# A change to a kernel

A Trainium2 kernel in raw Bass. Each change is traced through the code before it is run; then its result is given, and at the end why.

## The inputs

From the reference program:

~~~python
D_MODEL = 1024
BATCH = 1
SEQ = 256
DEPTH = 2
N_META = 16
ATT_BLOCK = 128
ATT_HEADS = 16
ATT_HEAD_DIM = 64
DN_HEADS = 8
DN_HEAD_DIM = 128
DN_CONV = 4
DN_CHUNK = 64
FFN_DIM = 2816
FFN_CONV = 3
N_ATTN_LAYERS = (DEPTH + 1) // 2
N_DN_LAYERS = DEPTH // 2
ATT_HD = ATT_HEADS * ATT_HEAD_DIM
DN_HD = DN_HEADS * DN_HEAD_DIM
ATT_IN = 4 * ATT_HD + ATT_HEADS
DN_IN = 4 * DN_HD + 2 * DN_HEADS
EPS = 1e-6
NEG = -1e30
N_A = DEPTH // 2
N_B = DEPTH - N_A
H_A = 16
NOPE_A = 64
ROPE_A = 32
V_A = 64
Q_LORA = 768
KV_LORA = 256
WIDTH_A = H_A * V_A
QBLOCK = 128
H_B = 16
HD_B = 64
WIDTH_B = H_B * HD_B
MOBA_BLOCK = 256
MOBA_TOPK = 3
QCHUNK = 8
THETA = 10000.0
LN_EPS = 1e-5
RMS_EPS = 1e-6
ALPHA = (2 * DEPTH) ** 0.25
BETA = (8 * DEPTH) ** (-0.25)
_drawn_inputs = setup_inputs
def setup_inputs(seed=0):
    out = dict(first_inputs(seed))
    for name, value in second_inputs(seed + 1).items():
        if name != "x":
            out[name + "_2"] = value
    return out
def setup_inputs(seed=0):
    import zlib
    import numpy as np
    out = dict(_drawn_inputs(seed))
    spreads = {}
    factors = {'mla_q_norm_2': 8.0, 'mla_kv_norm_2': 8.0}
    for name, (base, spread) in spreads.items():
        noise = np.random.default_rng([zlib.crc32(name.encode()), seed]).standard_normal(out[name].shape)
        drawn = base * np.exp(spread * noise) if base else spread * noise
        out[name] = __import__('jax').numpy.asarray(drawn.astype(out[name].dtype))
    for name, factor in factors.items():
        out[name] = (out[name] * factor).astype(out[name].dtype)
    return out
~~~

## The kernel

This version passes the check below. Parts that the changes do not touch are left out, as marked.

~~~python
from contextlib import ExitStack
import numpy as np
import concourse.bass as bass
from concourse import mybir
F32 = mybir.dt.float32
F32R = mybir.dt.float32r
ALU = mybir.AluOpType
ACT = mybir.ActivationFunctionType
AX = mybir.AxisListType.X
P = 128
D = 1024
KT = D // P
# ... lines 13 to 33 left out
def tables():
# ... lines 35 to 38 left out
    def rot(dim, copies):
# ... lines 40 to 43 left out
        return np.kron(np.eye(copies), m)
# ... lines 45 to 108 left out
class Steps:
# ... lines 110 to 117 left out
    def loop(self, start, stop, per, body):
        before = self.base + self.n
        with self.eng.Fori(start, stop) as i:
            self.base, self.n = (i - start) * per + before, 0
            body(i)
            assert self.n == per, (self.n, per)
        self.base, self.n = 0, before + (stop - start) * per
def wait(eng, sem, value):
    if not isinstance(value, int) or value > 0:
        eng.wait_ge(sem, value)
def build(nc, x, table, params, w, out, upto=99):
# ... lines 129 to 135 left out
    with ctx:
# ... lines 137 to 140 left out
        bank = [ctx.enter_context(nc.psum_tensor(f"bank{i}", [P, 512], F32)) for i in range(8)]
# ... lines 142 to 182 left out
        loaded = [sem(f"chunk{i}_loaded") for i in range(4)]
        hi_done, lo_done, chunk_used = sem("hi_done"), sem("lo_done"), sem("chunk_used")
        xt_ready, xh_ready, x_ready, ones_ready = sem("xt_ready"), sem("xh_ready"), sem("x_ready"), sem("ones_ready")
        act_step, dve_step, pool_step = sem("act_step"), sem("dve_step"), sem("pool_step")
# ... lines 187 to 195 left out
        q_n, k_n = put("q_n", [T]), put("k_n", [T])
        q_rp, k_rp = put("q_rp", [T], 64), put("k_rp", [T], 64)
        rp_raw = put("rp_raw", [T], 64)
# ... lines 199 to 211 left out
        q_copied, k_copied = sem("q_copied"), sem("k_copied")
        q_side, k_side = sem("q_side"), sem("k_side")
        qk_root = sem("qk_root")
        q_ready, k_ready, v_ready, gate_ready, th_ready = (sem(n) for n in (
            "q_ready", "k_ready", "v_ready", "gate_ready", "th_ready"))
# ... lines 217 to 267 left out
        def chunk(name, u, q):
            return u * 4 + (4 * unit0[name] + q)
        def chunk_width(name, q):
            return CHUNKS[KIND[name]][q]
        def split_hi(act, name, u, q):
            n, wd = chunk(name, u, q), chunk_width(name, q)
            act.wait_ge(loaded[q], u * 16 + 16 * (unit0[name] + 1))
            if unit0[name] or not isinstance(u, int) or u:
                act.wait_ge(chunk_used, n - 3)
            nc.scalar.activation(w_hi[:, q, 0:wd], raw[:, q, 0:wd], ACT.Copy).then_inc(hi_done, 1)
        def split_lo(dve, name, u, q):
            n, wd = chunk(name, u, q), chunk_width(name, q)
# ... lines 280 to 286 left out
        def weights_here(pe, name, u, q):
            pe.wait_ge(lo_done, chunk(name, u, q) + 1)
        def product(dst, q, w0, src, k, cols, first, last, m_cols=P):
            c0, c1 = cols
            hi, lo = w_hi[:, q, w0:w0 + m_cols], w_lo[:, q, w0:w0 + m_cols]
            nc.tensor.matmul(dst, hi, src[0][:, k, c0:c1], start=first, stop=False)
            nc.tensor.matmul(dst, hi, src[1][:, k, c0:c1], start=False, stop=False)
            return nc.tensor.matmul(dst, lo, src[0][:, k, c0:c1], start=False, stop=last)
        @block.sync
        def _(sp):
# ... lines 297 to 299 left out
            for name, kind, n in STREAM:
                def load(u):
                    w0 = 0
                    for q in range(4):
                        wd = chunk_width(name, q)
                        if unit0[name] or not isinstance(u, int) or u:
                            sp.wait_ge(lo_done, chunk(name, u, q) - 3)
# ... lines 307 to 326 left out
        def square(act, src, name, j, cols):
            n = sq0[name] + j
            wait(act, sq_used, n - 1)
# ... lines 330 to 340 left out
        def rms_root(act, name, count, cols, dst, where=7, e="rms"):
            act.wait_ge(sq_used, sq0[name] + dict(REDUCE)[name])
            nc.scalar.activation(dst[:, cols[0]:cols[1]], bank[where][:, cols[0]:cols[1]], ACT.Sqrt,
                                 bias=eps[e], scale=1.0 / count).then_inc(root_done, 1)
        def invert_root(dve, st, name, cols, src, dst):
            dve.wait_ge(root_done, root_no[name])
            st(nc.vector.reciprocal(dst[:, cols[0]:cols[1]], src[:, cols[0]:cols[1]]))
# ... lines 348 to 361 left out
        def x_split_act(act, src, cols, base, ready):
            for j in range(KT):
                act.wait_ge(ready[0], ready[1] + j + 1)
                nc.scalar.activation(x_hi[:, j, cols[0]:cols[1]], src[:, j, cols[0]:cols[1]], ACT.Copy).then_inc(xh_ready, 1)
# ... lines 366 to 390 left out
        def out_pe(pe, wname, norm, src, src_tiles, cols, first_wait, mean=False):
# ... lines 392 to 394 left out
            def tile(j, jr):
# ... lines 396 to 398 left out
                for q in (range(4) if down else (jr % 4,)):
# ... lines 400 to 405 left out
                    mm.then_inc(chunk_used, 1)
# ... lines 407 to 430 left out
        def out_tile_done(wname, j):
            if KIND[wname] == "down":
                return chunk(wname, j, 3) + 1
            return chunk(wname, j // 4, j % 4) + 1 if isinstance(j, int) else chunk(wname, 0, 0) + j + 1
# ... lines 435 to 445 left out
        def out_act(act, wname, norm, cols):
# ... lines 447 to 449 left out
            def tile(j, r):
                if KIND[wname] == "down":
                    split(j)
                act.wait_ge(chunk_used, out_tile_done(wname, j))
                nc.scalar.activation(m[:, j, c0:c1], bank[b_out + r][:, c0:c1], ACT.Copy).then_inc(m_ready, 1)
                n = j + sq0[norm]
                wait(act, sq_used, n - 1)
# ... lines 457 to 480 left out
        def ln_dve(dve, st, wname, n_ln):
            split = out_splits(dve, split_lo, wname)
            c0, c1 = META, T
            for j in range(KT):
                dve.wait_ge(chunk_used, out_tile_done(wname, j))
# ... lines 486 to 496 left out
            dve.wait_ge(m_ready, MB_LN[n_ln] + KT)
            g0 = (n_ln - 1) * KT
            for j in range(KT):
                st(nc.vector.scalar_tensor_tensor(m[:, j, c0:c1], m[:, j, c0:c1], pr("ln_g")[:, g0 + j:g0 + j + 1],
                                                  rstd[:, c0:c1], ALU.mult, ALU.mult))
            st.settle()
            for j in range(KT):
                nc.vector.tensor_scalar(h[:, j, c0:c1], m[:, j, c0:c1], pr("ln_b")[:, g0 + j:g0 + j + 1], None,
                                        ALU.add).then_inc(h_ready, 1)
        MB_LN = {1: 4 * KT, 2: 5 * KT}
        def ln_act(act, wname, n_ln):
            c0, c1 = META, T
            split = out_splits(act, split_hi, wname)
            for j in range(KT):
                split(j)
            for j in range(KT):
                act.wait_ge(m_ready, MB_LN[n_ln] + j + 1)
                square(act, m[:, j, c0:c1], f"var{n_ln}", j, (c0, c1))
            rms_root(act, f"var{n_ln}", D, (c0, c1), root, e="ln")
        SCALE = {0: 0.125, 1: 96 ** -0.5, 2: 0.125}
        def blocks(f):
            return BLK_A if f == 0 else BLK_B
        def span(f):
            return (0, T) if f == 0 else (META, T)
        def s_cols(f):
            at, res = 0, []
            for q0, q1 in blocks(f):
                n = q1 - blocks(f)[0][0]
                res.append((at, at + n))
                at += n
            return res
# ... lines 528 to 534 stand in the diff
            g = p + 8 * f
            cols = c0, c1 = span(f)
            src = {s: (q, 0, x_op, 0, KT) for q, s in enumerate("qkvg")}
# ... lines 538 to 554 stand in the diff
                mm = feature("k", bank[1][:, 0:c1 - c0])
                if f != 1:
                    mm.then_inc(chunk_used, 1)
            def sides():
                n = c1 - c0
                if f != 1:
                    pe.wait_ge(q_copied, g + 1)
                k_seen = g + 1 if f == 0 else p + 9
                if f == 0:
                    nc.tensor.matmul(bank[0][:, 0:n], head_ones, q_sq[:, 0:n], start=True, stop=True).then_inc(q_side, 1)
                    pe.wait_ge(k_copied, k_seen)
                    nc.tensor.matmul(bank[1][:, 0:n], head_ones, k_sq[:, 0:n], start=True, stop=True).then_inc(k_side, 1)
                elif f == 1:
                    nc.tensor.matmul(bank[0][0:64, 256:512], tb("rot32"), rp_raw[:, 0:n], start=True, stop=True).then_inc(q_side, 1)
                else:
                    nc.tensor.matmul(bank[0][:, 0:n], tb("rot64"), q_raw[:, 0:n], start=True, stop=True).then_inc(q_side, 1)
                    pe.wait_ge(k_copied, k_seen)
                    nc.tensor.matmul(bank[1][:, 0:n], tb("rot64"), k_raw[:, 0:n], start=True, stop=True).then_inc(k_side, 1)
            def values():
                wait(pe, v_ready, g)
                q, w0, op, t0, n = src["v"]
                weights_here(pe, name, p, q)
                for b, (b0, b1) in enumerate(blocks(f)):
                    if f == 1 and b == 1:
                        pe.wait_ge(q_copied, g + 1)
                    dst = bank[2][:, b * P:(b + 1) * P]
                    for k in range(n):
                        hi, lo = (t_[:, t0 + k, b0:b0 + P] for t_ in op)
                        wk = slice(w0 + k * P, w0 + (k + 1) * P)
                        nc.tensor.matmul(dst, hi, w_hi[:, q, wk], start=k == 0, stop=False)
# ... lines 585 to 594 stand in the diff
            pe.wait_ge(q_ready, g + 1)
            pe.wait_ge(k_ready, g + 1)
            wait(pe, o_taken, g)
            wait(pe, pt_taken, 2 * g)
            for hh in range(2):
                dst = bank[5 - hh]
                r = slice(64 * hh, 64 * hh + 64)
                for (q0, q1), (s0, s1) in zip(blocks(f), s_cols(f)):
                    n = s1 - s0
                    mm = nc.tensor.matmul(dst[:, s0:s1], q_n[r, q0 - c0:q0 - c0 + P], k_n[r, 0:n],
                                          start=True, stop=f == 2)
                    if f == 0:
                        mm = nc.tensor.matmul(dst[:, s0:s1], ones_r[:], rows_a[:, p * 2 + hh, 0:n],
                                              start=False, stop=True)
                    if f == 1:
                        r2 = slice(32 * hh, 32 * hh + 32)
                        mm = nc.tensor.matmul(dst[0:q1 - q0, s0:s1], q_rp[r2, q0 - c0:q1 - c0], k_rp[r2, 0:n],
                                              start=False, stop=True)
                mm.then_inc(s_done, 1)
        def pe_transposes(pe, f, p):
            g = p + 8 * f
            sc = s_cols(f)
            for hh in range(2):
                pe.wait_ge(p_ready, 2 * g + hh + 1)
                dst = (bank[6], bank[4])[hh]
                if f == 0:
                    lay = [(1, META, META + P, 0), (2, META, META + P, P), (2, META + P, T, 2 * P)]
                else:
                    lay = [(0, 0, P, 0), (1, 0, P, P), (1, P, 2 * P, 2 * P)]
                for b, k0, k1, at in lay:
                    mm = nc.tensor.transpose(dst[0:P, at:at + P], p_e[0:P, hh, sc[b][0] + k0:sc[b][0] + k1], ident)
                if f == 0:
                    for b in (1, 2):
                        mm = nc.tensor.transpose(bank[7][0:META, 256 * hh + (b - 1) * P:256 * hh + b * P],
                                                 p_e[0:P, hh, sc[b][0]:sc[b][0] + META], ident)
                    mm = nc.tensor.transpose(dst[0:META, 384:384 + META], p_e[0:META, hh, 0:META], ident[0:META, 0:META])
                mm.then_inc(pt_done, 1)
        def pe_outputs(pe, f, p):
            g = p + 8 * f
            pe.wait_ge(v_ready, g + 1)
            pe.wait_ge(pt_taken, 2 * g + 2)
            for hh in range(2):
                dst = bank[5][64 * hh:64 * hh + 64]
                vr = slice(64 * hh, 64 * hh + 64)
                if f == 0:
                    nc.tensor.matmul(dst[:, 0:T], v_s[0:META, 0, vr], pt0[:, hh, :], start=True, stop=False)
                    nc.tensor.matmul(dst[:, META:T], v_s[:, 1, vr], pt[:, hh, 0:256], start=False, stop=False)
                    mm = nc.tensor.matmul(dst[:, META + P:T], v_s[:, 2, vr], pt[:, hh, 256:384], start=False, stop=True)
                else:
                    nc.tensor.matmul(dst[:, 0:256], v_s[:, 0, vr], pt[:, hh, 0:256], start=True, stop=False)
                    mm = nc.tensor.matmul(dst[:, 128:256], v_s[:, 1, vr], pt[:, hh, 256:384], start=False, stop=True)
            mm.then_inc(o_done, 1)
        def attention_pe(pe, f):
            def aw(pe_, k):
                if f == 1 and k == 0:
                    pe_.wait_ge(lat_ready, KT)
                elif f == 2:
# ... lines 652 to 670 stand in the diff
            if f == 0:
                pe.wait_ge(rows_ready, 1)
            elif f == 1:
                pe.wait_ge(kr_ready, 1)
            step(1)
            with pe.Fori(2, PAIRS) as p:
                step(p)
            pe_scores(pe, f, PAIRS - 1)
            pe_transposes(pe, f, PAIRS - 1)
            pe_outputs(pe, f, PAIRS - 1)
        X_BASE = {"pre0": 0, "pre1": 8, "pre2": 16, "pre3": 24, "post3": 32, "ln1": 40}
        def small_pe(pe, name, dst, width):
            for q in range(4):
                weights_here(pe, name, 0, q)
                for t_ in range(2):
                    k = 2 * q + t_
                    pe.wait_ge(x_ready, {"w_forget": X_BASE["pre0"], "w_beta_a": X_BASE["pre2"],
                                         "w_k_rope": X_BASE["post3"]}[name] + k + 1)
                    mm = product(dst, q, t_ * width, x_op, k, (META, T) if name == "w_k_rope" else (0, T),
                                 k == 0, k == KT - 1)
                mm.then_inc(chunk_used, 1)
        def small_splits(eng, split, name):
            f_ = following(name, 0)
            for q in range(4):
                split(eng, *f_, q)
# ... lines 696 to 711 stand in the diff
                    st(nc.scalar.activation(q_raw[:, 0:n], bank[0][:, 0:n], ACT.Copy))
# ... lines 713 to 718 stand in the diff
                    nc.scalar.activation(k_sq[:, 0:n], bank[1][:, 0:n], ACT.Square).then_inc(k_copied, 1)
                else:
                    nc.scalar.activation(k_raw[:, 0:n], bank[1][:, 0:n], ACT.Copy).then_inc(k_copied, 1)
            def roots(p):
                if f == 0:
                    g = p
                    act.wait_ge(q_side, g + 1)
                    wait(act, q_ready, g)
                    nc.scalar.activation(q_sq[:, 0:n], bank[0][:, 0:n], ACT.Sqrt, bias=eps["rms"], scale=1.0 / 64).then_inc(qk_root, 1)
                    act.wait_ge(k_side, g + 1)
                    wait(act, k_ready, g)
                    nc.scalar.activation(k_sq[:, 0:n], bank[1][:, 0:n], ACT.Sqrt, bias=eps["rms"], scale=1.0 / 64).then_inc(qk_root, 1)
            def exps(p):
                g = p + 8 * f
                for hh in range(2):
                    act.wait_ge(max_ready, 2 * g + hh + 1)
                    bl = list(enumerate(zip(blocks(f), s_cols(f))))
                    for b, ((q0, q1), (s0, s1)) in bl:
                        r = slice(0, q1 - q0)
                        ins = nc.scalar.activation(p_e[r, hh, s0:s1], s_m[r, hh, s0:s1], ACT.Exp, bias=mx[r, hh, b:b + 1],
                                                   scale=SCALE[f], accum_out=rs[r, hh, b:b + 1])
                        if b == len(bl) - 1:
                            ins.then_inc(exp_done, 1)
                        else:
                            st(ins)
            def pt_copies(p):
                g = p + 8 * f
                for hh in range(2):
                    act.wait_ge(pt_done, 2 * g + hh + 1)
                    src = (bank[6], bank[4])[hh]
                    if f == 0:
                        nc.scalar.activation(pt0[:, hh, 0:META], src[0:META, 384:384 + META], ACT.Copy)
                        if hh:
                            nc.scalar.activation(pt0[:, :, META:T], bank[7][0:META, :].rearrange("p (h t) -> p h t", h=2),
                                                 ACT.Copy)
                    nc.scalar.activation(pt[:, hh, :], src[:, 0:384], ACT.Copy).then_inc(pt_taken, 1)
            def value_copy(p):
                g = p + 8 * f
                act.wait_ge(chunk_used, projected(f, p, "v"))
                if not (isinstance(p, int) and p == 0):
                    act.wait_ge(o_done, g)
                if f == 0:
                    nc.scalar.activation(v_s[0:META, 0, :], bank[2][0:META, 0:P], ACT.Copy)
                    nc.scalar.activation(v_s[:, 1:3, :], bank[2][:, P:3 * P], ACT.Copy).then_inc(v_ready, 1)
                else:
                    nc.scalar.activation(v_s[:, 0:2, :], bank[2][:, 0:2 * P], ACT.Copy).then_inc(v_ready, 1)
                act.wait_ge(chunk_used, projected(f, p, "g"))
                wait(act, gate_ready, g)
                nc.scalar.activation(th[:, 0:n], bank[3][:, 0:n], ACT.Tanh, scale=0.5).then_inc(th_ready, 1)
# ... lines 768 to 777 stand in the diff
                act.wait_ge(z_known, 1)
                st(nc.scalar.activation(sp_a[0:16], sp_c[0:16], ACT.Abs))
                st.settle()
                st(nc.scalar.activation(sp_b[0:16], sp_a[0:16], ACT.Exp, scale=-1.0))
# ... lines 782 to 794 stand in the diff
            step(1)
            per = 2 * nb + (2 if f == 0 else 1 if f == 1 else 0)
            st.loop(2, PAIRS - 1, per, step)
            step(PAIRS - 1)
            exps(PAIRS - 1)
            pt_copies(PAIRS - 1)
        def attention_dve(dve, st, f):
            c0, c1 = span(f)
            n = c1 - c0
            sc = s_cols(f)
            mask = tb("mask_a") if f == 0 else tb("mask_b")
            def maxima(p):
                g = p + 8 * f
                for hh in range(2):
                    dve.wait_ge(s_done, 2 * g + hh + 1)
                    src = bank[5 - hh]
                    if f == 0:
                        r = slice(0, META)
                        st(nc.vector.tensor_tensor(s_m[r, hh, 0:META], src[r, 0:META], mask[r, 0:META], ALU.add))
                        lo = META
                    else:
                        lo = 0
                    hi = sc[-1][1]
                    nc.vector.tensor_tensor(s_m[:, hh, lo:hi], src[:, lo:hi], mask[:, lo:hi], ALU.add).then_inc(s_taken, 1)
                for hh in range(2):
                    dve.wait_ge(s_taken, 2 * g + hh + 1)
                    for b, ((q0, q1), (s0, s1)) in enumerate(zip(blocks(f), sc)):
                        r = slice(0, q1 - q0)
                        st(nc.vector.tensor_reduce(mx[r, hh, b:b + 1], s_m[r, hh, s0:s1], AX, ALU.max, negate=True))
                st.settle()
                for hh in range(2):
                    nc.vector.tensor_scalar(mx[:, hh, :], mx[:, hh, :], SCALE[f], None, ALU.mult).then_inc(max_ready, 1)
            def norm(p, which):
                g = p + 8 * f
                raw, t_, dst, side, ready, bk = {
                    "q": (q_raw, q_sq, q_n, q_side, q_ready, 0), "k": (k_raw, k_sq, k_n, k_side, k_ready, 1)}[which]
                if which == "q":
                    wait(dve, k_ready, g)
                elif f == 0:
                    dve.wait_ge(q_ready, g + 1)
                if f == 0:
                    dve.wait_ge(qk_root, 2 * g + (1 if which == "q" else 2))
                    st(nc.vector.reciprocal(t_sin[:, 0:n], t_[:, 0:n]))
                    st.settle()
                    gain = pr("q_gain" if which == "q" else "k_gain")
                    nc.vector.scalar_tensor_tensor(dst[:, 0:n], raw[:, 0:n], gain, t_sin[:, 0:n], ALU.mult,
                                                   ALU.mult).then_inc(ready, 1)
                    return
                if f == 1:
                    if which == "k":
                        return
                    raw, dst, src, rr = rp_raw, q_rp, bank[0][0:64, 256:512], slice(0, 64)
# ... lines 847 to 852 left out
                st(nc.vector.tensor_tensor(dst[rr, 0:n], raw[rr, 0:n], cos, ALU.mult))
                st.settle()
                nc.vector.tensor_tensor(dst[rr, 0:n], dst[rr, 0:n], t_sin[rr, 0:n], ALU.add).then_inc(ready, 1)
            def norm_k(p):
                if f == 2:
# ... lines 858 to 860 left out
                    st(nc.vector.tensor_tensor(k_n[:, 0:n], k_raw[:, 0:n], tb("cos64"), ALU.mult))
                    st.settle()
                    nc.vector.tensor_tensor(k_n[:, 0:n], k_n[:, 0:n], t_sin[:, 0:n], ALU.add).then_inc(k_ready, 1)
                else:
                    norm(p, "k")
            def probs(p):
                g = p + 8 * f
                for hh in range(2):
                    dve.wait_ge(exp_done, 2 * g + hh + 1)
                    st(nc.vector.reciprocal(ri[:, hh, :], rs[:, hh, :]))
                    st.settle()
                    for b, ((q0, q1), (s0, s1)) in enumerate(zip(blocks(f), sc)):
                        r = slice(0, q1 - q0)
                        ins = nc.vector.tensor_scalar(p_e[r, hh, s0:s1], p_e[r, hh, s0:s1], ri[r, hh, b:b + 1], None, ALU.mult)
                        if b == len(sc) - 1:
                            ins.then_inc(p_ready, 1)
            def outputs(p):
                g = p + 8 * f
                dve.wait_ge(o_done, g + 1)
                wait(dve, o_ready, g)
                st(nc.vector.scalar_tensor_tensor(o_tmp[:, 0:n], bank[5][:, 0:n], 0.5, gate[:, 0:n], ALU.mult, ALU.mult))
                nc.vector.scalar_tensor_tensor(o_hi[:, p, c0:c1], bank[5][:, 0:n], 0.5, gate[:, 0:n],
                                               ALU.mult, ALU.mult).then_inc(o_taken, 1)
            def outputs_lo(p):
                g = p + 8 * f
                dve.wait_ge(o_taken, g + 1)
                nc.vector.tensor_tensor(o_lo[:, p, c0:c1], o_tmp[:, 0:n], o_hi[:, p, c0:c1].bitcast(F32),
                                        ALU.subtract).then_inc(o_ready, 1)
            def gates(p):
                g = p + 8 * f
                dve.wait_ge(th_ready, g + 1)
                wait(dve, o_taken, g)
                if f == 0:
                    nc.vector.tensor_scalar(gate[:, 0:n], th[:, 0:n], 1.0, None, ALU.add).then_inc(gate_ready, 1)
                else:
                    nc.vector.scalar_tensor_tensor(gate[:, 0:n], th[:, 0:n], 1.0, bank[3][:, 0:n], ALU.add,
                                                   ALU.mult).then_inc(gate_ready, 1)
# ... lines 898 to 907 stand in the diff
                z = sp_c[0:16]
                dve.wait_ge(ln_done, 1)
                dve.wait_ge(z_known, 1)
                st(nc.vector.scalar_tensor_tensor(sp_b[0:16], z, 0.0, sp_a[0:16], ALU.min, ALU.subtract))
                st.settle()
                st(nc.vector.tensor_tensor_scan(z, one_row[0:16, 0:T], sp_b[0:16], 0.0, ALU.mult, ALU.add))
                st.settle()
                st(nc.vector.memset(c_2[:], 0.0))
                st(nc.vector.tensor_scalar(sp_b[0:16], z, -8.0, None, ALU.mult))
                st.settle()
                st(nc.vector.tensor_scalar(rows_a[0:16, 0, :], z, -8.0, None, ALU.mult))
                st.settle()
                st(nc.vector.tensor_copy(c_2[0:16], rows_a[0:16, 0, :].bitcast(F32)))
                st(nc.vector.tensor_tensor(c_2[32:48], sp_b[0:16], rows_a[0:16, 0, :].bitcast(F32), ALU.subtract))
                st.settle()
                nc.vector.tensor_tensor(rows_a[:], c_2[:].unsqueeze(1).to_broadcast([P, 16, T]),
                                        tb("own_head_a").unsqueeze(2).to_broadcast([P, 16, T]),
                                        ALU.mult).then_inc(rows_ready, 1)
# ... lines 926 to 936 stand in the diff
                splits(p, (3,))
            per = 1 + (2 if f == 0 else 0) + 2 * len(sc) + 2 + {0: 2, 1: 2, 2: 4}[f]
            step(1)
            st.loop(2, PAIRS - 1, per, step)
            step(PAIRS - 1)
            maxima(PAIRS - 1)
            probs(PAIRS - 1)
            outputs(PAIRS - 1)
            outputs_lo(PAIRS - 1)
        one_row = sb("one_row", [T], 64)
        bg_split = sem("bg_split")
        def ffn_span(f):
            return (0, T) if f == 0 else (META - CONV_PAST, T)
        def ffn_pe(pe, f):
            cols = c0, c1 = ffn_span(f)
            name = f"w_up{f}"
            def unit(u):
                for r in range(2):
                    g = u * 2 + (r + FT * f)
                    if not (isinstance(u, int) and u == 0 and f == 0):
                        pe.wait_ge(conv_done, g - 1)
                    for half in range(2):
                        q = 2 * r + half
                        weights_here(pe, name, u, q)
                        for k in range(KT):
                            if isinstance(u, int) and u == 0 and q == 0:
                                pe.wait_ge(x_ready, X_BASE[f"pre{2 * f + 1}"] + k + 1)
                            mm = product(bank[q][:, c0:c1], q, k * P, x_op, k, cols, k == 0, k == KT - 1)
                        mm.then_inc(chunk_used, 1)
            unit(0)
# ... lines 967 to 974 left out
        def ffn_act(act, st, f):
            c0, c1 = ffn_span(f)
            o0 = 0 if f == 0 else META
            def taps(u, r):
                g = u * 2 + (r + FT * f)
                for half, y in ((0, g_y), (1, u_y)):
                    act.wait_ge(chunk_used, chunk(f"w_up{f}", u, 2 * r + half) + 1)
                    if half == 0 and not (isinstance(u, int) and u == 0 and f == 0):
                        act.wait_ge(prod_ready, g - 1)
                    nc.scalar.activation(y[:, r, o0:T], bank[2 * r + half][:, o0:T], ACT.Copy,
                                         scale=conv_w(f, u * 2 + r, half, 2)).then_inc(tap_ready, 1)
            def rest(u, r):
# ... lines 987 to 991 left out
                nc.scalar.activation(hid_op[0][:, u * 2 + r, o0:T], hid[:, r, o0:T], ACT.Copy).then_inc(hid_hi_ready, 1)
# ... lines 993 to 1043 left out
        def dn_pe(pe):
            def feature(d, which):
                weights_here(pe, "w_dn", d, which)
                for k in range(KT):
                    mm = product(bank[which][:, 0:T], which, k * P, x_op, k, (0, T), k == 0, k == KT - 1)
                mm.then_inc(chunk_used, 1)
            def prepare(d):
# ... lines 1051 to 1053 left out
                wait(pe, dn["kt_out"], 3 * d)
                wait(pe, dn["at"], d)
                wait(pe, dn["qk"], d)
# ... lines 1057 to 1072 left out
            def step(d):
                first = isinstance(d, int) and d == 0
                for which, b in ((0, 0), (1, 1), (2, 2)):
                    if which < 2:
                        wait(pe, dn["root"], 2 * d + which - 1 if not first else 0)
                    else:
                        wait(pe, dn["conv"], 3 * d if not first else 0)
                    feature(d, which)
# ... lines 1081 to 1089 left out
                feature(d, 3)
# ... lines 1091 to 1104 left out
            def level(lv):
                def x_of(hd):
# ... lines 1107 to 1110 left out
                    wait(pe, dn["x_out"], g - 1)
# ... lines 1112 to 1115 left out
                def update(hd):
                    g = lv * DNH + hd
                    pe.wait_ge(dn["x_out"], g + 1)
                    wait(pe, dn["d"], g - 1)
# ... lines 1120 to 1132 left out
            for c in range(NC):
                cc = slice(c * C, (c + 1) * C)
                def first_half(hd):
                    g = c * DNH + hd
                    if c:
                        pe.wait_ge(dn["s_new"], g - DNH + 1)
                        wait(pe, dn["r"], g - 1 - DNH)
                        nc.tensor.matmul(bank[hd % 2][0:C, 0:P], kn_all[:, hd, cc], s_t[:, hd, :], start=True,
                                         stop=True).then_inc(dn["ks"], 1)
                def second_half(hd):
# ... lines 1143 to 1150 left out
                    wait(pe, dn["u_out"], g - 1)
                    nc.tensor.matmul(bank[2 + hd % 2][0:C, 0:P], d_tr[:, hd, cc], rhs, start=True, stop=True).then_inc(dn["u"], 1)
                def third(hd):
                    g = c * DNH + hd
                    pe.wait_ge(dn["u_out"], g + 1)
                    wait(pe, dn["o_out"], g - 1)
# ... lines 1157 to 1160 left out
                    if c < NC - 1:
                        wait(pe, dn["s_new"], g - 1)
# ... lines 1163 to 1171 left out
            for hd in range(DNH):
                pe.wait_ge(dn["osq"], hd + 1)
                wait(pe, dn["oroot"], hd - 1)
# ... lines 1175 to 1178 left out
        def dn_conv_w(d, which, tap):
            cw = pr("dn_conv").rearrange("p (h a t) -> p h a t", h=DNH, a=3)
            return cw[:, d, which, tap:tap + 1]
        def dn_act(act, st):
            bb = slice(32, 40)
            small_splits(act, split_hi, "w_beta_a")
            act.wait_ge(chunk_used, chunk("w_beta_a", 0, 3) + 1)
# ... lines 1186 to 1194 left out
            def tap(d, which, y):
                act.wait_ge(chunk_used, chunk("w_dn", d, which) + 1)
                nc.scalar.activation(y[:, 0:T], bank[which][:, 0:T], ACT.Copy, scale=dn_conv_w(d, which, 3)).then_inc(dn["tap"], 1)
            def silu_sq(d, which, y, s):
                act.wait_ge(dn["conv"], 3 * d + which + 1)
# ... lines 1200 to 1202 left out
            def main(d):
                first = isinstance(d, int) and d == 0
                wait(act, dn["st"], 2 * d if not first else 0)
# ... lines 1206 to 1209 left out
                wait(act, dn["v_st"], d)
# ... lines 1211 to 1216 left out
            def roots(d):
                for which, s in ((0, q_sq), (1, k_sq)):
                    act.wait_ge(dn["ssq"], 2 * d + which + 1)
                    nc.scalar.activation(s[:, 0:T], bank[which][:, 0:T], ACT.Sqrt, bias=eps["rms"]).then_inc(dn["root"], 1)
            def out_gate(d):
                act.wait_ge(chunk_used, chunk("w_dn", d, 3) + 1)
                nc.scalar.activation(o_gate[:, d, :], bank[3][:, 0:T], ACT.Silu).then_inc(dn["gate"], 1)
            def prep(d):
                act.wait_ge(dn["row"], d + 1)
                wait(act, dn["qd"], d)
# ... lines 1227 to 1229 left out
                for c in range(NC):
                    nc.scalar.activation(vb_all[:, d, c, :], bank[5][0:C, c * P:(c + 1) * P], ACT.Copy,
                                         scale=bg_t[:, c, bass.ds(d, 1)]).then_inc(dn["vt_out"], 1)
                act.wait_ge(dn["erow"], d + 1)
                st(nc.scalar.activation(g_last[:, d, :], e_row[:].rearrange("p (c t) -> p c t", c=NC)[:, :, C - 1],
                                        ACT.Copy))
# ... lines 1236 to 1239 left out
                for c in range(NC):
                    nc.scalar.activation(kd_all[:, d, c, :], bank[4][0:C, c * P:(c + 1) * P], ACT.Copy,
                                         scale=dec[:, (c + 1) * C - 1:(c + 1) * C]).then_inc(dn["kt_out"], 1)
            def splits(d, qs):
                for q in qs:
                    split_hi(act, *following("w_dn", d), q)
            main(0)
            splits(0, (0, 1))
            roots(0)
            value(0)
            splits(0, (2,))
            out_gate(0)
            splits(0, (3,))
            act.wait_ge(dn["bgt"], 1)
            nc.scalar.activation(bg_t[:], bank[5][0:C, 0:NC * 64], ACT.Copy).then_inc(dn["bgt_out"], 1)
            act.wait_ge(dn["bgt_out"], 1)
            nc.scalar.activation(eg_t[:], bg_t[:, :, 32:40], ACT.Exp).then_inc(dn["eg"], 1)
            def step(d):
                main(d)
                splits(d, (0, 1))
                prep(d - 1)
                value(d)
                splits(d, (2,))
                roots(d)
                out_gate(d)
                splits(d, (3,))
# ... lines 1266 to 1269 left out
            def level(lv):
                for hd in range(DNH):
                    g = lv * DNH + hd
                    act.wait_ge(dn["x"], g + 1)
                    wait(act, dn["dd"], g - 1)
                    nc.scalar.activation(x_st[:, hd % 2, :], bank[hd % 2][0:C, 0:TP], ACT.Copy).then_inc(dn["x_out"], 1)
# ... lines 1276 to 1278 left out
            for c in range(NC):
                for hd in range(DNH + 1):
                    if hd < DNH:
# ... lines 1282 to 1286 left out
                        nc.scalar.activation(u_st[:, hd % 2, :], bank[2 + hd % 2][0:C, 0:P], ACT.Copy).then_inc(dn["u_out"], 1)
                    if hd:
                        g = c * DNH + hd - 1
                        act.wait_ge(dn["o"], g + 1)
                        nc.scalar.activation(o_raw[:, hd - 1, c * C:(c + 1) * C], bank[4 + (hd - 1) % 2][:, 0:C],
                                             ACT.Copy).then_inc(dn["o_out"], 1)
            for hd in range(DNH):
                act.wait_ge(dn["o_out"], 2 * DNH + hd + 1)
                wait(act, dn["osum"], hd - 1)
# ... lines 1296 to 1300 left out
        def o_root(act, hd):
            act.wait_ge(dn["osum"], hd + 1)
            wait(act, dn["ot"], hd - 1)
            dst = (root, root2)[hd % 2]
            nc.scalar.activation(dst[:], bank[6 + hd % 2][:, 0:T], ACT.Sqrt, bias=eps["rms"],
                                 scale=1.0 / P).then_inc(dn["oroot"], 1)
        def dn_dve(dve, st):
            bb = slice(32, 40)
            small_splits(dve, split_lo, "w_beta_a")
            dve.wait_ge(chunk_used, chunk("w_beta_a", 0, 3) + 1)
# ... lines 1311 to 1324 left out
            def conv(d, which, y):
                dve.wait_ge(dn["tap"], 3 * d + which + 1)
                for back in (1, 2, 3):
                    ins = nc.vector.scalar_tensor_tensor(y[:, back:T], bank[which][:, 0:T - back], dn_conv_w(d, which, 3 - back),
# ... lines 1329 to 1334 left out
            def norms(d):
                for which, (y, s, dst, scale) in enumerate(((q_y, q_sq, q_st, P ** -0.5), (k_y, k_sq, k_st, 1.0))):
                    dve.wait_ge(dn["root"], 2 * d + which + 1)
                    wait(dve, dn["st"], 2 * d + which)
                    st(nc.vector.reciprocal(t_sin[:, 0:T], s[:, 0:T]))
                    st.settle()
                    if which == 0 and not (isinstance(d, int) and d == 0):
# ... lines 1342 to 1344 left out
                    nc.vector.scalar_tensor_tensor(dst[:, PAD:TP], y[:, 0:T], scale, t_sin[:, 0:T], ALU.mult,
# ... lines 1346 to 1365 left out
            def splits(d, qs):
                for q in qs:
                    split_lo(dve, *following("w_dn", d), q)
            convs(0)
            splits(0, (0, 1, 2))
            norms(0)
            splits(0, (3,))
# ... lines 1373 to 1385 left out
            def step(d):
                convs(d)
                splits(d, (0, 1))
                prep(d - 1)
                splits(d, (2,))
                norms(d)
                splits(d, (3,))
# ... lines 1393 to 1426 left out
            for hd in range(DNH):
                dve.wait_ge(dn["oroot"], hd + 1)
                wait(dve, dn["ot"], hd)
# ... lines 1430 to 1444 left out
        def dn_pool(pool):
            def step(d):
                pool.wait_ge(dn["a1"], d + 1)
                wait(pool, dn["at"], d)
# ... lines 1449 to 1460 left out
            def level(lv):
                for hd in range(DNH):
                    g = lv * DNH + hd
                    wait(pool, dn["x"], g - 1)
# ... lines 1465 to 1469 left out
        def latent_pe(pe):
            c0, c1 = META, T
            for j in range(KT):
# ... lines 1473 to 1479 left out
                mm.then_inc(chunk_used, 1)
# ... lines 1481 to 1492 left out
        def latent_act(act, st):
# ... lines 1494 to 1496 left out
            for j in range(KT):
                act.wait_ge(chunk_used, out_tile_done("w_latent", j))
                nc.scalar.activation(m[:, j, c0:c1], bank[j % 2][:, c0:c1], ACT.Copy).then_inc(z_lat, 1)
# ... lines 1500 to 1505 left out
            act.wait_ge(chunk_used, chunk("w_k_rope", 0, 3) + 1)
            nc.scalar.activation(kr_raw[:], bank[5][0:64, c0:c1], ACT.Copy).then_inc(kr_seen, 1)
            for j in range(KT):
                act.wait_ge(lat_t, j + 1)
                nc.scalar.activation(lat_op[0][:, j, c0:c1], m[:, j, c0:c1], ACT.Copy).then_inc(lat_hi_ready, 1)
# ... lines 1511 to 1563 left out
        def _(act):
            st = Steps(act, act_step)
            act.wait_ge(s_in, 48)
            nc.scalar.activation(ones_r[:], ones, ACT.Copy).then_inc(ones_ready, 1)
            nc.scalar.activation(sum_gc_r[:], tb("sum_gc"), ACT.Copy).then_inc(ones_ready, 1)
            nc.scalar.activation(sum_beta_r[:], tb("sum_beta"), ACT.Copy).then_inc(ones_ready, 1)
# ... lines 1570 to 1573 left out
            act.wait_ge(chunk_used, chunk("w_forget", 0, 3) + 1)
# ... lines 1575 to 1631 left out
        def _(pool):
            nc.gpsimd.memset(g_pad[:], 0.0)
            ffn_pool(pool, 0)
            pool.wait_ge(chunk_used, chunk("w_down0", KT - 1, 3) + 1)
# ... lines 1636 to 1641 left out
def lay_out(inp):
# ... lines 1643 to 1678 left out
    where, width = param_columns()
    par = np.zeros((P, width), f32)
# ... lines 1681 to 1728 left out
~~~

## The check

Each version is built for the chip and then run in the instruction-level simulator with its race detector on. The run must end, and the outputs must be finite and agree with the reference within bounds. A version can fail by a data race, a semaphore race, a deadlock, NaN or inf, wrong values, a read of memory that it has not written, or a refusal by the build. The simulator fills memory that was never written with NaN and refuses most reads of bytes that still belong to an earlier tile.

## Change 1, to the kernel above

~~~diff
--- before.py
+++ after.py
@@ -528,7 +528,7 @@
         def name_of(f):
             return ("w_attn", "w_mla", "w_moba")[f]
         def projected(f, p, which):
-            q = {"q": (0, 1, 0), "k": (1, 2, 1), "v": (2, 2, 2), "g": (3, 3, 3)}[which][f]
+            q = {"q": (0, 0, 0), "k": (1, 2, 1), "v": (2, 2, 2), "g": (3, 3, 3)}[which][f]
             return chunk(name_of(f), p, q) + 1
         def pe_project(pe, f, p, aw):
             name = name_of(f)
@@ -538,17 +538,18 @@
             if f == 1:
                 src = {"q": (0, 0, lat_op, 0, QL), "r": (1, 0, lat_op, 0, QL), "k": (2, 0, lat_op, QL, KVL),
                        "v": (2, KVL * P, lat_op, QL, KVL), "g": (3, 0, x_op, 0, KT)}
-            def feature(s, dst, width=P):
+            def feature(s, dst, width=P, part=None):
                 q, w0, op, t0, n = src[s]
                 weights_here(pe, name, p, q)
-                for k in range(n):
+                for k in part or range(n):
                     if s == "q" and isinstance(p, int) and p == 0:
                         aw(pe, k)
                     mm = product(dst, q, w0 + k * width, op, t0 + k, cols, k == 0, k == n - 1)
                 return mm
-            def q_and_k():
+            def queries():
                 wait(pe, q_ready, g)
                 feature("q", bank[0][:, 0:c1 - c0]).then_inc(chunk_used, 1)
+            def keys():
                 if f == 1:
                     feature("r", bank[0][:, 256:512], 64).then_inc(chunk_used, 1)
                 wait(pe, k_ready, g)
@@ -585,10 +586,13 @@
                         nc.tensor.matmul(dst, hi, w_lo[:, q, wk], start=False, stop=False)
                         mm = nc.tensor.matmul(dst, lo, w_hi[:, q, wk], start=False, stop=k == n - 1)
                 mm.then_inc(chunk_used, 1)
-            def gates():
-                wait(pe, gate_ready, g)
-                feature("g", bank[3][:, 0:c1 - c0]).then_inc(chunk_used, 1)
-            return q_and_k, sides, values, gates
+            def gates(part=range(KT)):
+                if 0 in part:
+                    wait(pe, gate_ready, g)
+                mm = feature("g", bank[3][:, 0:c1 - c0], part=part)
+                if KT - 1 in part:
+                    mm.then_inc(chunk_used, 1)
+            return queries, keys, sides, values, gates
         def pe_scores(pe, f, p):
             g = p + 8 * f
             c0, c1 = span(f)
@@ -652,19 +656,19 @@
                     pe_.wait_ge(x_ready, X_BASE["ln1"] + k + 1)
             def step(p):
                 first = isinstance(p, int) and p == 0
-                q_and_k, sides, values, gates = pe_project(pe, f, p, aw)
-                q_and_k()
+                queries, keys, sides, values, gates = pe_project(pe, f, p, aw)
+                queries()
                 if not first:
                     pe_scores(pe, f, p - 1)
-                if f == 1:
-                    values()
-                    sides()
-                else:
-                    sides()
-                    values()
+                keys()
+                values()
+                sides()
+                before = KT // 2 if f == 1 else 0
+                if before:
+                    gates(range(before))
                 if not first:
                     pe_transposes(pe, f, p - 1)
-                gates()
+                gates(range(before, KT))
                 if not first:
                     pe_outputs(pe, f, p - 1)
             step(0)
@@ -696,16 +700,13 @@
         def attention_act(act, st, f):
             c0, c1 = span(f)
             n = c1 - c0
-            def copies(p):
+            def copy_q(p):
                 g = p + 8 * f
                 if f == 1:
                     if not (isinstance(p, int) and p == 0):
                         act.wait_ge(s_done, 2 * g)
                     act.wait_ge(chunk_used, projected(f, p, "q"))
                     st(nc.scalar.activation(q_n[:, 0:n], bank[0][:, 0:n], ACT.Copy))
-                    nc.scalar.activation(rp_raw[:, 0:n], bank[0][0:64, 256:512], ACT.Copy).then_inc(q_copied, 1)
-                    act.wait_ge(chunk_used, projected(f, p, "k"))
-                    nc.scalar.activation(k_n[:, 0:n], bank[1][:, 0:n], ACT.Copy).then_inc(k_ready, 1)
                     return
                 act.wait_ge(chunk_used, projected(f, p, "q"))
                 if f == 0:
@@ -713,6 +714,13 @@
                     nc.scalar.activation(q_sq[:, 0:n], bank[0][:, 0:n], ACT.Square).then_inc(q_copied, 1)
                 else:
                     nc.scalar.activation(q_raw[:, 0:n], bank[0][:, 0:n], ACT.Copy).then_inc(q_copied, 1)
+            def copy_k(p):
+                if f == 1:
+                    act.wait_ge(chunk_used, chunk(name_of(f), p, 1) + 1)
+                    nc.scalar.activation(rp_raw[:, 0:n], bank[0][0:64, 256:512], ACT.Copy).then_inc(q_copied, 1)
+                    act.wait_ge(chunk_used, projected(f, p, "k"))
+                    nc.scalar.activation(k_n[:, 0:n], bank[1][:, 0:n], ACT.Copy).then_inc(k_ready, 1)
+                    return
                 act.wait_ge(chunk_used, projected(f, p, "k"))
                 if f == 0:
                     st(nc.scalar.activation(k_raw[:, 0:n], bank[1][:, 0:n], ACT.Copy))
@@ -768,10 +776,11 @@
             def splits(p, qs):
                 for q in qs:
                     split_hi(act, *following(name_of(f), p), q)
-            copies(0)
+            copy_q(0)
             splits(0, (0,))
+            copy_k(0)
+            splits(0, (1, 2))
             roots(0)
-            splits(0, (1, 2))
             value_copy(0)
             splits(0, (3,))
             if f == 0:
@@ -782,13 +791,13 @@
                 st.settle()
                 nc.scalar.activation(sp_a[0:16], sp_b[0:16], ACT.Ln, bias=ones[0:16, 0:1]).then_inc(ln_done, 1)
             def step(p):
-                copies(p)
+                copy_q(p)
                 splits(p, (0,))
+                exps(p - 1)
+                copy_k(p)
+                splits(p, (1, 2))
                 roots(p)
-                exps(p - 1)
-                splits(p, (1,))
                 pt_copies(p - 1)
-                splits(p, (2,))
                 value_copy(p)
                 splits(p, (3,))
             nb = len(blocks(f)) - 1
@@ -898,10 +907,9 @@
             def splits(p, qs):
                 for q in qs:
                     split_lo(dve, *following(name_of(f), p), q)
-            splits(0, (0,))
+            splits(0, (0, 1, 2))
             norm(0, "q")
             norm_k(0)
-            splits(0, (1, 2))
             gates(0)
             splits(0, (3,))
             if f == 0:
@@ -926,11 +934,10 @@
             def step(p):
                 splits(p, (0,))
                 maxima(p - 1)
+                probs(p - 1)
+                splits(p, (1, 2))
                 norm(p, "q")
-                splits(p, (1,))
-                probs(p - 1)
                 norm_k(p)
-                splits(p, (2,))
                 outputs(p - 1)
                 outputs_lo(p - 1)
                 gates(p)
~~~

### Trace

1. The diff, hunk by hunk.
- `projected`: for `f == 1`, "q" now maps to chunk 0 instead of chunk 1. This is a threshold on `chunk_used`.
- `feature` gains `part`, and `q_and_k` splits into `queries` (bank 0) and `keys` (bank 0 columns 256:512 for `f == 1`, then bank 1).
- `gates(part)` covers bank 3. `gate_ready` is waited on when 0 is in `part`, and `chunk_used` rises when `KT - 1` is.
- PE `step` becomes queries, scores(p-1), keys, values, sides, half of gates (`f == 1` only), transposes, the remaining gates, outputs.
- ACT `copies` splits into `copy_q` and `copy_k`. The `rp_raw` copy gets its own wait on chunk 1.
- ACT prologue and step are reordered: `exps` comes before `copy_k`, and `splits(p, (1, 2))` before `roots`.
- DVE prologue and step are reordered: `probs` and `splits(p, (1, 2))` come before `norm`.

2. Counts on `chunk_used`. Let b = `chunk(name, p, 0)`. For `f` 0 and 2 the increments come from queries (b+1), keys (b+2), values (b+3) and gates (b+4). For `f == 1` they come from "q" (b+1), "r" (b+2), values, which shares chunk 2 with "k" (b+3), and the second half of gates (b+4). `gates(range(4))` does not contain 7 and adds nothing, and `gates(range(4, 8))` adds one. For `f != 1`, `range(0, 8)` both waits and increments. Every unit gives four increments in chunk order, so each threshold names one matmul. The `st` calls per step are the same in number, so both `per` values hold.

3. Does the split gate group survive the transposes between its halves? The group is in bank 3, with `start` at k = 0 and `stop` at k = 7. The transposes for `f == 1` write banks 6 and 4. The Trainium skill, "PSUM — Partial Sum Buffer", states that a first matmul or transpose clears written-bits only in the bank holding its output. Bank 3 keeps its bits and k = 4..7 accumulate correctly.

4. Is there a cycle in the first attention layer (`f == 0`, g = p)? For p = 0, PE runs queries, keys and values on weights split earlier. `wait(pe, v_ready, 0)` is skipped. ACT runs `copy_q(0)` at b+1, the split of the next chunk 0 at `n - 3` = b+1, `copy_k(0)` at b+2, and the splits of chunks 1 and 2 at b+2 and b+3. Values precedes sides and needs nothing from ACT on this trip, so b+3 arrives. Sides gets `q_copied` 1 and `k_copied` 1, `roots(0)` follows, and DVE reaches `norm(0, "q")`.

For p = 3, scores(2) needs `q_ready` 3 and `k_ready` 3 (DVE step 2), `o_taken` 2 (`outputs(1)`, DVE step 2) and `pt_taken` 4 (`pt_copies(1)`, ACT step 2). DVE `maxima(2)` follows at `s_done` 5 and 6, ACT `exps(2)` at `max_ready` 5 and 6, and DVE `probs(2)` at `exp_done` 5 and 6. Values(3) needs `v_ready` 3 from `value_copy(2)`. Transposes(2) needs `p_ready` 5 and 6, raised before DVE stops at `splits(3, (1, 2))`. `value_copy(3)` needs `o_done` 3, and outputs(2) needs `pt_taken` 6 from `pt_copies(2)`, which stands earlier on ACT. The last trip, p = 7, and the tail scores(7), transposes(7), outputs(7) use the same relations. The waits form no loop.

5. Buffers in `f == 0`. `copy_q(p)` overwrites `q_raw` and `q_sq` after b+1, and queries waited for `q_ready` g, the end of the previous `norm`. `keys` waits for `k_ready` g in the same way. Sides rewrites bank 0 only after `pe.wait_ge(q_copied, g + 1)` and bank 1 only after `k_copied`. DVE rewrites `q_n` after `qk_root`, which follows `q_side`. The Trainium skill, "TensorE: Matmul & The Clock Gate", states that matmuls start and end in program order, so scores(p-1) has finished reading by then. `exps(p - 1)` rewrites `p_e` after `pt_copies(p - 2)` waited on `pt_done`. While ACT's `copy_q` reads bank 0, PE writes banks 5, 4, 1 and 2. This layer is ordered throughout.

6. Bank 0 in `f == 1`, first trip (p = 0, g = 8, n = 256 from the block layout `dst[:, 0:256]`). PE issues `feature("q", bank[0][:, 0:c1 - c0]).then_inc(chunk_used, 1)`, giving b+1. Scores are skipped. The next PE work is `feature("r", bank[0][:, 256:512], 64)`, whose only wait is `weights_here(pe, name, p, 1)` on `lo_done`. ACT runs `act.wait_ge(chunk_used, projected(f, p, "q"))`, now b+1, then `activation(q_n[:, 0:n], bank[0][:, 0:n], ACT.Copy)`. Before the change this threshold was b+2, after the "r" group had ended.

Does anything hold the "r" matmuls behind that copy, or the copy behind them? The `lo_done` value for chunk 1 of this unit comes from splits made for the preceding stream unit, which ACT issued before `copy_q(0)`. The copy increments only `act_step`, an ACT step counter, and no printed PE line in `keys` waits on it. `wait(pe, k_ready, g)` stands after the "r" feature. `pe.wait_ge(q_copied, g + 1)` stands later still, in values. Both accesses span 128 partitions, since `product` uses `m_cols=P`. The Trainium skill, "PSUM — Partial Sum Buffer", states that a TensorE write and a ScalarE read in one bank and quadrant collide even on disjoint columns. The ACT read of columns 0:256 and the PE writes of columns 256:512 in bank 0 are unordered.

7. Later trips of `f == 1`. For p = 3 (g = 11), scores(2) lies between queries and keys on PE. ACT first runs `act.wait_ge(s_done, 2 * g)`, that is 22, raised by the last matmul of scores(2). The copy of bank 0 is therefore released at the moment PE moves on to "r". The waits inside scores (`q_ready` 11, `k_ready` 11, `o_taken` 10, `pt_taken` 20) all come from step 2 and carry no knowledge of `copy_q(3)`. For p = 7 the value is 30, with the same result. The conflict recurs on all eight trips.

8. Remaining places in `f == 1`. The `rp_raw` copy waits for b+2 and reads columns 256:512. PE is then in banks 1 and 2, and sides rewrites bank 0 only after `q_copied` g+1, waited on in values at `b == 1`. That increment needs b+2, the split of the next chunk 0 and `exps(p - 1)`, so values is not blocked for ever. `k_n` is written after b+3 and after the `s_done` wait. The early half of gates waits for `gate_ready` g from DVE `gates(p - 1)`, which depends on the previous unit alone. These accesses are closed.

9. `f == 2`. `norm(p, "q")` and `norm_k(p)` are now adjacent in the step and share `t_sin`. The deciding lines, 847 to 852 and 858 to 860, are left out. This layer runs after `f == 1` in any case.

10. Weighing. No operand, shape or allocation changes, so no refusal by the build is expected. Semaphore counts agree and no cycle was found. The first attention layer should run clean. The first fault met should be the missing order between the ACT read of `bank[0][:, 0:n]` and the PE writes of `bank[0][:, 256:512]` at p = 0 of `f == 1`. It is absent on every schedule and every trip. The two byte ranges are disjoint, so a pass is conceivable only if conflicts are judged by address alone. The check counts a PSUM bank conflict as a data race, so that is the forecast.

Verdict before the run: it fails with a data race (chance of passing: 10 in 100).

### Result

The version failed with a data race.

~~~text
PsumBankConflict: PSUM bank conflict (core 0): Activation READ(bank0) and the earlier PE WRITE(bank0) both use PSUM bank 0, partitions 0-31, and nothing orders them: the earlier instruction is PE instruction #6840 and engine Activation is only synchronized with PE instructions through #6822.
Prior Instruction I-4276 :  PE Matmult out=[dt.float32@bank0_set+256:[[512, 128], [1, 256]]] in=[dt.float32r@lat_hi_70_set+1376:[[2176, 128], [1, 256]], dt.float32r@w_lo_set+1344:[[4096, 128], [1, 128]]] start_tensor_calc=False stop_tensor_calc=True tile_size=(128, 128) tile_position=(0, 0)  update:S[chunk_used]++1
Current Instruction I-7546 : ACT Activation wait:S[chunk_used]>=253 out=[dt.float32@q_n_53_set:[[272, 128], [1, 256]]] in=[dt.float32@bank0_set:[[512, 128], [1, 256]], 0, 1, 0] func=ActivationFunctionType.Copy  update:S[act_step]++1
~~~

## Trying a fix

Step 6 found this fault: `chunk_used>=253` is its b+1. Activation is synchronized through PE #6822, the end of "q"; #6840 ends the 18 matmuls of "r" in bank 0. A repair can order copy and "r"; restoring the second `projected` entry, which set it off, needs no new semaphore.

~~~diff
--- before.py
+++ after.py
@@ -529,5 +529,5 @@
             return ("w_attn", "w_mla", "w_moba")[f]
         def projected(f, p, which):
-            q = {"q": (0, 0, 0), "k": (1, 2, 1), "v": (2, 2, 2), "g": (3, 3, 3)}[which][f]
+            q = {"q": (0, 1, 0), "k": (1, 2, 1), "v": (2, 2, 2), "g": (3, 3, 3)}[which][f]
             return chunk(name_of(f), p, q) + 1
         def pe_project(pe, f, p, aw):
~~~

At p = 0 the copy waits for 254, raised by #6840. Later writes to bank 0 wait for `q_copied` or `q_ready`. The "r" group needs only `lo_done` from the preceding unit, and values needs `q_copied` after `exps(p - 1)`, so no cycle appears. The remaining risk is the third layer, where `norm` and `norm_k` share `t_sin`; they were already adjacent in the passing prologue, so a left-out wait likely covers them. A pass is favoured. Chance of passing: 87 in 100.

The patched version passed the check.

The run confirms that the threshold removes the conflict in the simulator; the patched version was not run on a chip. The patch cures the fault: the copy into `q_n` now follows the last "r" matmul. It gives up the overlap of that copy with the "r" group, and the ACT work behind the copy in the step, the split of the next chunk 0 and `exps(p - 1)`, now comes after "r" too; the rest of the change stays. The forecast's "left-out wait" around `t_sin` is a guess at lines 858 to 860. No other printed place needs mending.

## Why change 1 failed

The rule is the one cited in step 6 from the Trainium skill, "PSUM — Partial Sum Buffer": a TensorE write and a ScalarE read in one bank and quadrant collide even on disjoint columns. Before the change, the entry `"q": (0, 1, 0)` kept the read behind the "r" group. On a chip an overlap would raise `PSUM_COLLISION` and can give `q_n` wrong values (not run).

The trace in hindsight. Step 6 decided it, with the lowered threshold and no wait but `lo_done` ahead of the "r" matmuls. The result settles the doubt in step 10: the check judges two engines' accesses to PSUM by bank and quadrant, not by address. Step 6 took the origin of the `lo_done` value for chunk 1 from preceding splits that are only partly printed; the message bears out its conclusion. The gap of 18 does not tell the trip: on a later trip the `s_done` wait would leave ACT synchronized through the last scores matmul, again 18 before the end of "r". It fits p = 0, where step 6 expects the fault to be met first. That the conflict recurs on later trips, as step 7 holds, was not shown by a run. Step 9 rested on left-out lines; the patched version keeps the same DVE order, which clears it in the simulator only.

To carry over. When a change lowers a semaphore threshold in front of a PSUM read in raw Bass, list every matmul group that writes the same bank and quadrant, at any columns, and check for each that the read waits for it or that it waits for the read.
